# Two-layer transformer trunk: recurrent mixing, attention, memory attention and gated feed-forward

A Trainium2 kernel in Tile, and a series of changes to it. Each change is traced through the code, then its result is given.

The kernel runs a two-layer trunk over 512 positions: chunked recurrent heads and memory attention in the first layer, softmax attention and memory attention in the second, and a gated feed-forward after each. Generators for the phases are advanced by `weave` according to their costs, so the code order of the emitted instructions mixes several phases, and Tile adds the semaphores and hands out slots per tag. Most projections split fp32 operands into two F32R parts and sum three matmul products in PSUM. In `ffn`, units 0 to 5 run on unnormalised input while `normed` prepares `Nh`, `Nl`, `Mh` and `Ml`; later units go through `plain` or through `seven`, which uses seven block products in place of eight. The hidden units are then split into two parts by `halves` and contracted with `ffn_out` into `xT`.

## The kernel

This version passes the check below. Parts that the changes do not touch are left out, as marked.

~~~python
import math
from contextlib import ExitStack
import numpy as np
import concourse.bass as bass
import concourse.tile as tile
from concourse import mybir
from concourse._compat import with_exitstack
F32 = mybir.dt.float32
F32R = mybir.dt.float32r
AF = mybir.ActivationFunctionType
ALU = mybir.AluOpType
AX = mybir.AxisListType
I32 = mybir.dt.int32
PSUM = bass.MemoryType.PSUM
P = 128
S = 512
KD = 8
NPAIR = 6
NFF = 22
NMEM = 256
NCH = 8
RMS_EPS = 1e-6
LN_X_EPS = 64e-5
_VEC = [
# ... lines 25 to 33 left out
VOFF = {}
# ... lines 35 to 38 left out
NVEC = _o
_CST = [("ident", 128), ("ones_d", 2), ("blk1", 128), ("blkc", 128), ("hs1", 2), ("hsm", 2),
        ("m1", 128), ("i64", 64), ("x0", 128)]
COFF = {}
# ... lines 43 to 46 left out
NCST = _o
# ... lines 48 to 50 left out
    def put(name, a):
        o, n = COFF[name]
        c[:, o:o + n] = a
# ... lines 54 to 69 left out
def weave(gens, tc=None):
    live = [[g[0], float(g[1]), 0.0, 0.0, g[2] if len(g) > 2 else 0, None] for g in gens]
    now = 0.0
    while live:
# ... lines 74 to 86 left out
        if callable(y):
            e[5] = y
            continue
        cost, wait = y if isinstance(y, tuple) else (y, 0)
        now += cost
        e[2] += cost
        e[3] = now + wait
@with_exitstack
def trunk_kernel(ctx, tc, A, out):
    nc = tc.nc
    PE, V, SC, GP = nc.tensor, nc.vector, nc.scalar, nc.gpsimd
    cp = ctx.enter_context(tc.tile_pool(name="cp", bufs=1))
    wp = ctx.enter_context(tc.tile_pool(name="wp", bufs=3))
    dp = ctx.enter_context(tc.tile_pool(name="dp", bufs=1, space=bass.MemoryType.DRAM))
    banks = {}
    def open_banks(stack, **n):
        for k, b in n.items():
            banks[k] = stack.enter_context(tc.tile_pool(name="ps" + k, bufs=b, space=PSUM))
    open_banks(ctx, D=2)
    cst = cp.tile([P, NCST], F32, name="cst")
    vec = cp.tile([P, NVEC], F32, name="vec")
    r1h = cp.tile([P, KD, S], F32R, name="r1h", tag="r1h")
    r1l = cp.tile([P, KD, S], F32R, name="r1l", tag="r1l")
    acc = cp.tile([P, S], F32, name="acc")
    rho = cp.tile([P, S], F32, name="rho")
    rc = cp.tile([P, 4], F32, name="rc")
    def C(name, lo=0, n=None):
        o, w = COFF[name]
        return cst[:, o + lo:o + lo + (w if n is None else n)]
    def Vc(name, i):
        return vec[:, VOFF[name][0] + i:VOFF[name][0] + i + 1]
    def ps_d(shape=(P, S)):
        return banks["D"].tile(list(shape), F32, name="psd", tag="psd")
    def ps_s(shape=(P, S)):
        return banks["S"].tile(list(shape), F32, name="pss", tag="pss")
    def ps_l(shape=(P, S)):
        return banks["L"].tile(list(shape), F32, name="psl", tag="psl")
    def ps_f():
        return banks["F"].tile([P, S], F32, name="psf", tag="psf")
    def ups():
        return ps_s((P, 8, 64))
    def open_tmp(stack, n):
        banks["tmp"] = stack.enter_context(tc.tile_pool(name="ep", bufs=n))
    def tmp(dt=F32, shape=(P, S)):
        return banks["tmp"].tile(list(shape), dt, name="tmp", tag="tmp")
    lo_on = [0]
    def split_w(raw, n, src=None):
        hi = wp.tile([P, 1024], F32R, name="whi", tag="whi")
        lo = wp.tile([P, 1024], F32R, name="wlo", tag="wlo")
        SC.copy(hi[:, :n], raw)
        if src is not None:
            SC.activation(lo[:, :n], raw, AF.Copy, scale=-1.0)
            GP.dma_start(lo[:, :n], src, accum_op=ALU.add)
        else:
            V.tensor_tensor(lo[:, :n], raw, hi[:, :n], op=ALU.subtract)
        return hi, lo
    def load_w(src, n=1024, lo=None):
        raw = wp.tile([P, 1024], F32, name="wraw", tag="wraw", bufs=2)
        nc.sync.dma_start(raw[:, :n], src)
        return split_w(raw[:, :n], n, src if (lo_on[0] if lo is None else lo) else None)
    def mm3(ps, wh, wl, ah, al, start, stop):
        PE.matmul(ps, wh, ah, start=start, stop=False)
        PE.matmul(ps, wh, al, start=False, stop=False)
        PE.matmul(ps, wl, ah, start=False, stop=stop)
    K8 = list(range(8))
    dense_at = [None]
    def behind_dense():
        return tc.issue_after(dense_at[0].ins)
    def dense(ps, units, act, order=None, start=True, stop=True):
        ks = [(w, j, k) for w, kk in units for j, k in enumerate(kk)]
        if order is not None:
            ks = [next(q for q in ks if q[2] == k) for k in order]
        for n, ((wh, wl), j, k) in enumerate(ks):
            ah, al = act(k)
            PE.matmul(ps, wh[:, j * P:(j + 1) * P], ah, start=start and n == 0, stop=False)
            dense_at[0] = PE.matmul(ps, wh[:, j * P:(j + 1) * P], al, start=False, stop=False)
            yield 432
        for n, ((wh, wl), j, k) in enumerate(ks):
            dense_at[0] = PE.matmul(ps, wl[:, j * P:(j + 1) * P], act(k)[0], start=False,
                                    stop=stop and n == len(ks) - 1)
            if n % 2 or n == len(ks) - 1:
                yield 432 if n % 2 else 216
    def run(g):
        for y in g:
            assert not callable(y) or y()
    def pair_of(h_, l_):
        return lambda k: (h_[:, k], l_[:, k])
    def split_to(h_, l_, src):
        SC.copy(h_, src)
        V.tensor_tensor(l_, src, h_, op=ALU.subtract)
    def rsqrt_small(pool, a, n):
        r = pool.tile([P, 8], F32, name="rsq", tag="rsq")
        q = pool.tile([P, 8], F32, name="rsq2", tag="rsq2")
        V.tensor_scalar(r[:, :n].bitcast(I32), a.bitcast(I32), -0.5, 1597463007.0, op0=ALU.mult, op1=ALU.add)
        for _ in range(3):
            V.tensor_tensor(q[:, :n], r[:, :n], r[:, :n], op=ALU.mult)
            V.scalar_tensor_tensor(q[:, :n], q[:, :n], -0.5, a, op0=ALU.mult, op1=ALU.mult)
            V.scalar_tensor_tensor(r[:, :n], q[:, :n], 1.5, r[:, :n], op0=ALU.add, op1=ALU.mult)
        return r
    def norm_tile(src, m, gain, h_, l_):
        sq = acc if m == 0 else tmp()
        SC.activation(sq[:], src, AF.Square)
        if m:
            V.tensor_tensor(acc[:], acc[:], sq[:], op=ALU.add)
        if gain is not None:
            scaled_split(src, m, gain, h_, l_)
    def scaled_split(src, m, gain, h_, l_):
        return (SC.activation(h_[:, m], src, AF.Copy, scale=Vc(gain, m)),
                V.scalar_tensor_tensor(l_[:, m], src, Vc(gain, m), h_[:, m], op0=ALU.mult, op1=ALU.subtract))
    norm_at = [None]
    def norm_steps(acc_, rho_, n=4, rc_=None, tied=False):
# ... lines 198 to 203 left out
        a = cp.tile([P, 8], F32, name="rha", tag="rha")
# ... lines 205 to 216 left out
    def norm_rho(*args):
        run(norm_steps(*args))
    def mem_attention(l, score, cost, dst, pr_tile, pt_tile):
        prs, pts = {}, {}
        def rows(f, hh):
            st = cp.tile([P, 16], F32, name="mst", tag="mst", bufs=2)
# ... lines 223 to 239 left out
        def turn(f, hh):
            for kt in range(2):
                ps = ps_s()
                for qt in range(4):
                    o = (qt % 2) * 256 + kt * P
                    PE.transpose(ps[:, qt * P:(qt + 1) * P], prs[f, hh, qt // 2][:, o:o + P], C("ident"))
                yield 430
                t_ = pts[f, hh, kt] = pt_tile(f, hh, kt)
                SC.copy(t_, ps[:])
        def values(f):
            pso = ps_s()
            for kt in range(2):
                for hh in range(2):
                    hs = slice(hh * 64, hh * 64 + 64)
                    PE.matmul(pso[hs, :], vm[l][:, kt, (f * 2 + hh) * 64:(f * 2 + hh + 1) * 64], pts[f, hh, kt],
                              start=kt == 0, stop=kt == 1)
            yield 1720
            dst(f, pso)
# ... lines 258 to 267 left out
    def mem_cost(score):
        return 2 * (2 * (2 * score + 2 * 430) + 1720)
    def out_ahead(l, act, order, n, pre):
        for m in range(n):
            w = load_w(A["w_out"][l, m])
            ps = ps_d()
            pre.append((w, ps))
            yield from dense(ps[:], [(w, K8)], act, order=order, stop=False)
    def out_proj(l, act, gain, h_, l_, xT, order, pre=(), done=()):
        for m in range(KD):
            if m < len(pre):
                w, ps = pre[m]
                run(dense(ps[:], [(w, K8)], act, order=[k for k in order if k not in done], start=False))
            else:
                w = load_w(A["w_out"][l, m])
                ps = ps_f() if m in (2, 3) else ps_d()
                run(dense(ps[:], [(w, K8)], act, order=order))
            V.tensor_tensor(xT[:, m], xT[:, m], ps[:], op=ALU.add)
            norm_tile(xT[:, m], m, gain, h_, l_)
    PLAIN_RAW, BY_SEVEN = 6, (6, 7, 8, 10, 11, 12, 14, 15, 16, 18, 19)
    T1, T3, T2, T4 = range(4)
    def normed(k4, l, hp, xT, Nh, Nl, Mh, Ml):
        x2 = [tmp() for _ in range(2)]
        for u in range(2):
            k = k4 + 4 * u
            V.scalar_tensor_tensor(x2[u][:], xT[:, k], Vc(f"ln2_{l}", k), rho[:], op0=ALU.mult, op1=ALU.mult)
            split_to(Nh[:, k], Nl[:, k], x2[u][:])
        q = lambda i: x2[i // 2][:, i % 2 * 256:i % 2 * 256 + 256]
        su = hp.tile([P, 7, S], F32, name="raw", tag="raw", bufs=2)[:].rearrange("p a s -> p (a s)")[:, 0:1024]
        s_ = [su[:, i * 256:(i + 1) * 256] for i in range(4)]
        V.tensor_tensor(s_[T1], q(1), q(0), op=ALU.subtract)
        V.tensor_tensor(s_[T3], q(1), q(3), op=ALU.subtract)
        V.tensor_tensor(s_[T2], q(3), s_[T1], op=ALU.subtract)
        V.tensor_tensor(s_[T4], q(2), s_[T2], op=ALU.subtract)
        split_to(*(t[:, 2 * k4:2 * k4 + 2].rearrange("p a s -> p (a s)") for t in (Mh, Ml)), su)
    def ffn(l, hp, U, M, N, new_u, xT, after, last=None):
        (Uh, Ul), (Mh, Ml), (Nh, Nl) = U, M, N
        sp = hp.tile([P, 7, S], F32, name="sp", tag="sp")
        hid32 = {j: sp[:, j] for j in range(6)}
        def conv(g, j):
            c = tmp()
            SC.activation(c[:], g, AF.Identity, scale=Vc(f"cw2_{l}", j), bias=Vc(f"cb_{l}", j))
            conv_rest(c, g, j)
            return c
        def conv_rest(c, g, j):
            V.scalar_tensor_tensor(c[:, 1:S], g[:, 0:S - 1], Vc(f"cw1_{l}", j), c[:, 1:S], op0=ALU.mult, op1=ALU.add)
            V.scalar_tensor_tensor(c[:, 2:S], g[:, 0:S - 2], Vc(f"cw0_{l}", j), c[:, 2:S], op0=ALU.mult, op1=ALU.add)
            SC.activation(c[:], c[:], AF.Gelu)
        def plain(j, act, normed_):
            wg = load_w(A["ffn_in"][l, j, 0])
            wv = load_w(A["ffn_in"][l, j, 1])
            pg = ps_f()
            run(dense(pg[:], [(wg, K8)], act))
            pv = ps_f()
            run(dense(pv[:], [(wv, K8)], act))
            if normed_:
                c = conv(pg[:], j)
                V.tensor_tensor(hid32[j], pv[:], c[:], op=ALU.mult)
                return
            g = tmp()
            V.tensor_tensor(g[:], pg[:], rho[:], op=ALU.mult)
            c = conv(g[:], j)
            v = tmp()
            V.tensor_tensor(v[:], pv[:], rho[:], op=ALU.mult)
            V.tensor_tensor(hid32[j], v[:], c[:], op=ALU.mult)
        XN = lambda k0, h: [tuple(t[:, k0 + k, h * 256:h * 256 + 256] for t in (Nh, Nl)) for k in range(4)]
        XT = lambda i: [tuple(t[:, 2 * k + i // 2, i % 2 * 256:i % 2 * 256 + 256] for t in (Mh, Ml)) for k in range(4)]
        def prod(ps, w, x):
            (wh, wl), o = w
            for k in range(4):
                for n in range(2):
                    PE.matmul(ps, wh[:, o + k * P:o + k * P + P], x[k][n], start=k == n == 0, stop=False)
            for k in range(4):
                PE.matmul(ps, wl[:, o + k * P:o + k * P + P], x[k][0], start=False, stop=k == 3)
        def seven(j):
            raw = hp.tile([P, 7, S], F32, name="raw", tag="raw", bufs=2)
            g_, v_ = A["ffn_in"][l, j, 0], A["ffn_in"][l, j, 1]
            G1, S2, V2, G2, S3, S1, V1 = range(7)
            S4 = V1
            for o, src in ((V1, v_[:, 0:S]), (G1, g_[:, 0:S]), (V2, v_[:, S:2 * S]), (G2, g_[:, S:2 * S])):
                nc.sync.dma_start(raw[:, o], src)
            V.tensor_tensor(raw[:, S3:S1 + 1], raw[:, G1:V2 + 1:2], raw[:, V1:V1 + 1].to_broadcast([P, 2, S]), op=ALU.add)
            V.tensor_tensor(raw[:, S2], raw[:, S1], raw[:, G1], op=ALU.add)
            two = lambda o: split_w(raw[:, o:o + 2].rearrange("p a s -> p (a s)"), 1024)
            w_g1s2, w_s3s1, w_v2g2 = two(G1), two(S3), two(V2)
            V.tensor_tensor(raw[:, S4], raw[:, S2], raw[:, G2], op=ALU.add)
            w_s4 = split_w(raw[:, S4], S)
            h1, h2 = slice(0, 256), slice(256, 512)
            f1, f2, f3, f4 = (ps_f() for _ in range(4))
            g, c, v = tmp(), tmp(), tmp()
            prod(f1[:, h1], (w_g1s2, 0), XN(0, 0))
            SC.copy(g[:, h1], f1[:, h1])
            prod(f2[:, h1], (w_g1s2, S), XT(T2))
            V.tensor_tensor(g[:, h2], g[:, h1], f2[:, h1], op=ALU.subtract)
            prod(f1[:, h2], (w_s3s1, 0), XT(T3))
            V.tensor_tensor(c[:, h1], f1[:, h2], g[:, h2], op=ALU.subtract)
            prod(f3[:, h2], (w_s3s1, S), XT(T1))
            prod(f3[:, h1], (w_v2g2, 0), XT(T4))
            V.tensor_tensor(g[:, h2], g[:, h2], f3[:, h2], op=ALU.subtract)
            V.tensor_tensor(v[:].rearrange("p (a s) -> p a s", a=2), c[:, h1].unsqueeze(1).to_broadcast([P, 2, 256]),
                            f3[:].rearrange("p (a s) -> p a s", a=2), op=ALU.add)
            prod(f4[:, h1], (w_v2g2, S), XN(4, 0))
            prod(f4[:, h2], (w_s4, 0), XN(4, 1))
            V.tensor_tensor(g[:], g[:], f4[:], op=ALU.add)
            SC.activation(c[:], g[:], AF.Identity, scale=Vc(f"cw2_{l}", j), bias=Vc(f"cb_{l}", j))
            conv_rest(c, g[:], j)
            V.tensor_tensor(hid32[j], v[:], c[:], op=ALU.mult)
        hid = {}
        def halves(j, h, lo):
            hid[j] = h, lo
            split_to(h, lo, hid32[j])
        for j in range(PLAIN_RAW):
            plain(j, pair_of(Uh, Ul), False)
            if j < 4:
                normed(j, l, hp, xT, Nh, Nl, Mh, Ml)
        u32 = [new_u(i, F32) for i in range(2)]
        for j in range(6, NFF):
            hid32[j] = u32[(j - 6) // 8][:, (j - 6) % 8]
        for j in range(PLAIN_RAW, NFF):
            if j in BY_SEVEN:
                seven(j)
            else:
                plain(j, pair_of(Nh, Nl), True)
            if j == NFF - 2:
                hl = [hp.tile([P, 7, S], F32R, name="hl", tag="raw", bufs=2) for _ in range(2)]
                for k in range(8, 15):
                    halves(k, hl[0][:, k - 8], hl[1][:, k - 8])
# ... lines 395 to 397 left out
        sl = hp.tile([P, 7, S], F32R, name="sl", tag="sp")
        for k in range(15, NFF):
            halves(k, uh[:, k - 15], sl[:, k - 15])
        for m in range(KD):
            us = []
            for lo, n in ((8, 7), (0, 8), (15, 7)):
                us.append((load_w(A["ffn_out"][l, m][:, lo * P:(lo + n) * P], n * P), list(range(lo, lo + n))))
            if m == KD - 1 and last is not None:
                last(us, lambda k: hid[k])
                break
            ps = ps_d()
            run(dense(ps[:], us, lambda k: hid[k]))
            V.tensor_tensor(xT[:, m], xT[:, m], ps[:], op=ALU.add)
            after(m)
    top, bot = slice(0, 64), slice(64, 128)
    HS = (top, bot)
    actx = ExitStack()
    open_banks(actx, S=4, L=2)
    open_tmp(actx, 6)
    lp = actx.enter_context(tc.tile_pool(name="lp", bufs=1))
    kmT0 = lp.tile([P, 2, NMEM], F32, name="kmT0")
    vm0 = lp.tile([P, 2, 256], F32, name="vm0")
    vm = {0: vm0}
    kv1 = dp.tile([2, P, 2, 256], F32, name="kv1", tag="kv1")
    gsh = lp.tile([P, S], F32R, name="gsh")
    gsl = lp.tile([P, S], F32R, name="gsl")
    zw = lp.tile([P, S], F32R, name="zw")
    E = lp.tile([P, NCH, 65], F32, name="E")
    Tt3 = lp.tile([P, 3, NCH, 64], F32, name="Tt3")
    Tts = [Tt3[:, n_] for n_ in range(3)]
    om = lp.tile([P, 18], F32, name="om")
    blk1 = lp.tile([P, P], F32R, name="blk1")
    zs = lp.tile([P, S], F32R, name="zs")
    kneg = lp.tile([P, 6], F32, name="kneg")
    oka, kah = (lp.tile([P, 6], F32, name=n_) for n_ in ("oka", "kah"))
    aw0h = lp.tile([P, 12], F32, name="aw0h")
    Xs = [lp.tile([P, 8, 16], F32, name="Xs" + "ab"[n_]) for n_ in range(2)]
    kp = actx.enter_context(tc.tile_pool(name="kp", bufs=1))
    def kt_(name, shape=(P, S), bufs=None, dt=F32):
        if bufs is None:
            return kp.tile(list(shape), dt, name=name, tag=name)
        return kp.tile(list(shape), dt, name=name, tag=name, bufs=bufs)
    def flat(t, n):
        return t[:].rearrange("p a b c -> p (a b c)").rearrange("p (m s) -> p m s", m=n)
    def bc8(ap):
        return ap.unsqueeze(1).to_broadcast([P, 8, 64])
    def lora_load(idx):
        raw = wp.tile([P, 1024], F32, name="wraw", tag="wraw", bufs=2)
        nc.sync.dma_start(raw[:], A["lora"][idx])
        return raw
# ... lines 448 to 451 left out
    lraw = wp.tile([P, 1024], F32, name="wraw", tag="wraw", bufs=2)
# ... lines 453 to 458 left out
    kraw = wp.tile([P, 1024], F32, name="wraw", tag="wraw", bufs=2)
# ... lines 460 to 472 left out
    mrc = lp.tile([P, 4], F32, name="mrc")
    def lora_split(idx, raw, parts=1):
        hi, lo = zip(*((wp.tile([P, 1024], F32R, name="whi", tag="whi"), wp.tile([P, 1024], F32R, name="wlo", tag="wlo"))
# ... lines 476 to 542 left out
    def mem_kv():
        for l in range(2):
# ... lines 545 to 551 left out
            for u in range(2):
                wh, wl = load_w(A["w_memv"][l, u])
                for j in range(4):
                    k = u * 4 + j
                    for t in range(2):
# ... lines 557 to 559 left out
                        PE.matmul(pt, mh[:, k, ts], wh[:, ws], start=k == 0, stop=False)
                        PE.matmul(pt, ml[:, k, ts], wh[:, ws], start=False, stop=False)
                        PE.matmul(pt, mh[:, k, ts], wl[:, ws], start=False, stop=k == 7)
                    yield 650
            for t in range(2):
                SC.activation(vm_[:, t], ps[t][:, :256], AF.Copy, scale=mrc[:, t:t + 1])
            if l:
                nc.sync.dma_start(kv1[0], km)
                nc.sync.dma_start(kv1[1], vm_)
    MEMKV_COST = 2 * (16 * 648 + 8 * 650) + 600
    def c3(ap):
        return ap.rearrange("p (c t) -> p c t", c=NCH)
    I64 = COFF["i64"][0]
    def head_rsqrt(sq, sel, fix, bank, tied=False):
        ps = bank()
# ... lines 575 to 581 left out
        bc = tmp()
        V.tensor_copy(bc[:].rearrange("p (g c) -> p g c", c=64), r[:].unsqueeze(2).to_broadcast([P, 8, 64]))
        pt = bank()
        for t in range(4):
            PE.transpose(pt[:, t * P:(t + 1) * P], bc[:, t * P:(t + 1) * P], C("ident"))
        yield pt
    U = [(c, h, HS[h], HS[1 - h]) for c in range(NCH) for h in range(2)]
    MC = 16 * 80
    d2s = [dp.tile([2, 8, 2, 4, NCH, 32], F32, name="d2" + "ab"[n_], tag="d2" + "ab"[n_]) for n_ in range(2)]
    def prepare(i, T):
        weight = lambda j: load_w(A["wA"][i * 3 + j], lo=i > 1 or (i == 1 and j == 2))
        if i:
            T["w"] = weight(1)
        wa = kt_("wa", (P, 2, P))
        for h in range(2):
            nc.sync.dma_start(wa[HS[h]], A["wa2"][i].rearrange("p (a f) -> p a f", a=2))
        wah = kt_("wah", (P, 2, P), dt=F32R)
        wal = kt_("wal", (P, 2, P), dt=F32R)
        split_to(wah[:], wal[:], wa[:])
        pz = ps_s()
        pa = ps_s()
        PE.matmul(pz[:], wah[:, 0], zw[:], start=True, stop=False)
        PE.matmul(pa[:], wah[:, 1], zs[:], start=True, stop=False)
# ... lines 605 to 607 left out
        sig = tmp()
        SC.activation(sig[:], pz[:], AF.Tanh, scale=0.5, bias=aw0h[:, 6 + i:7 + i])
        V.tensor_scalar(sig[:], sig[:], 0.5, 0.5, op0=ALU.mult, op1=ALU.add)
        th = kt_("a")
        SC.activation(th[:], pa[:], AF.Tanh, scale=0.5, bias=aw0h[:, i:i + 1])
        def proj(j, nm, nxt):
            w = T.pop("w")
            if nxt is not None:
                T["w"] = weight(nxt)
            ps = ps_d()
            yield from dense(ps[:], [(w, K8)], hact)
            p_ = tmp()
            V.tensor_tensor(p_[:], ps[:], rho[:], op=ALU.mult)
            d = kt_("v", bufs=2) if nm == "v" else kt_("krv", bufs=2)
            SC.activation(d[:], p_[:], AF.Copy, scale=om[:, j * 6 + i:j * 6 + i + 1])
            V.scalar_tensor_tensor(d[:, 1:S], p_[:, 0:S - 1], Vc("mu_" + nm, i), d[:, 1:S], op0=ALU.mult, op1=ALU.add)
            T[nm] = d
        dE = kt_("dE", (P, NCH), bufs=3)
        Ei = kt_("Ei")
        KB = kt_("KB", (P, NCH, 3, 64), bufs=2)
        AR = kt_("AR", (P, NCH, 2, 64), bufs=2)
# ... lines 629 to 632 left out
        def decay():
            cum = tmp()
            V.tensor_tensor_scan(cum[:], acc[:], sig[:], 0.0, op0=ALU.mult, op1=ALU.add)
            SC.activation(E[:, :, 1:65], c3(cum[:]), AF.Exp, scale=-math.exp(-0.5))
            SC.copy(dE[:], E[:, :, 64])
            SC.activation(Ei[:], cum[:], AF.Exp, scale=math.exp(-0.5))
            yield 0
        def keys():
# ... lines 641 to 661 left out
            d1 = dp.tile([2, 4, NCH, 16, 16], F32, name="d1", tag="d1", bufs=2)
# ... lines 663 to 706 left out
        def bonus():
# ... lines 708 to 713 left out
            yield 0
            pb = ps_s()
            PE.matmul(pb[:], blk1[:], rkh[:], start=True, stop=False)
            PE.matmul(pb[:], blk1[:], rkl[:], start=False, stop=True)
# ... lines 718 to 730 left out
        V.tensor_tensor(bon[:], T["pb"][:], T["v"][:], op=ALU.mult)
        T.update(KB=KB, AR=AR, dE=dE, bon=bon, Tt=Tt)
    PREP_COST = 24 * 648 + 860 + 700 + 430 + MC + 430
    def front(i, T, nxt=None):
        v, KB, AR, Tt, Lc, Tc = c3(T["v"][:]), T["KB"], T["AR"], T["Tt"], T["Lc"], T["Tc"]
        ML = kt_("ML", (P, 2, NCH, 192), bufs=2)
        for c4 in range(2):
            ps = [ps_s((P, 4, 128)) for _ in range(2)]
            for c in range(4):
                cc = c4 * 4 + c
                for h in range(2):
                    PE.matmul(ps[h][:, c], KB[HS[h], cc, 1 - h:3 - h].rearrange("p s t -> p (s t)"),
                              AR[HS[h], cc].rearrange("p s t -> p (s t)"), start=True, stop=True)
            for h in range(2):
                V.tensor_tensor(ML[:, h, c4 * 4:c4 * 4 + 4, 0:128], ps[h][:],
                                C("m1").unsqueeze(1).to_broadcast([P, 4, 128]), op=ALU.mult)
            yield 1000
        Rq = kt_("Rq", (P, 8, 64), bufs=2)
        SC.copy(Rq[:], AR[:, :, 1, :])
        VT = kt_("VT", (P, 3, NCH, 64), bufs=2)
        def rows_kb():
            ps = [ups(), ups()]
            for c in range(8):
                for h in range(2):
                    PE.transpose(ps[h][:, c], KB[HS[h], c, 1 - h:3 - h].rearrange("p s t -> p (s t)"),
                                 cst[HS[h], I64:I64 + 64])
            for h in range(2):
                SC.copy(ML[:, h, :, 128:192], ps[h][:])
        def rows_av():
            ps = [ups(), ups()]
            for c in range(8):
                for h in range(2):
                    PE.matmul(ps[h][HS[h], c], AR[HS[h], c, 0], cst[HS[h], I64:I64 + 64], start=True, stop=True)
                for h in range(2):
                    PE.matmul(ps[h][HS[1 - h], c], v[HS[h], c], C("blkc", h * 64, 64)[HS[h]], start=True, stop=True)
            for h in range(2):
                SC.copy(VT[:, h], ps[h][:])
        rows_av()
        yield 1000
        rows_kb()
        yield 800
        if nxt is not None:
            yield lambda: "scores" in nxt
        else:
            yield 0, 9000
        def tied():
            order = ExitStack()
            for ins in (dense_at[0],) if nxt is None else (nxt["keys"], *nxt["scores"]):
                order.enter_context(tc.issue_after(ins.ins))
            return order
# ... lines 781 to 783 left out
        if nxt is None:
            tc.keep_in_program_order(tn)
        ps = ps_s((P, 8, 16))
        for c2 in range(0, 8, 2):
            with tied():
                for c in (c2, c2 + 1):
                    for u in range(4):
                        rw = slice(u * 32, u * 32 + 32)
                        PE.matmul(ps[rw, c], Lc[rw, c], Tc[rw, c, 16:32], start=True, stop=True,
                                  tile_position=(u * 32, u * 32))
            if c2 < 6:
                yield 200
        Y = kt_("Y", (P, NCH, 16))
        with tied():
            SC.copy(Y[:], ps[:])
            for u in range(4):
                rw = slice(u * 32, u * 32 + 32)
                tt = SC.copy(Tt[rw, :, u % 2 * 32:u % 2 * 32 + 32], Tc[rw])
                if nxt is None and u == 0:
                    tc.keep_in_program_order(tt)
        yield 200, 600
        ps = ps_s((P, 8, 16))
        for c in range(8):
            for u in range(4):
                rw = slice(u * 32, u * 32 + 16)
                PE.matmul(ps[rw, c], Tn[rw, c, 0:16], Y[rw, c], start=True, stop=True, tile_position=(u * 32, u * 32))
            if c in (1, 3, 5):
                yield 200
        for u in range(4):
            rw = slice(u * 32, u * 32 + 16)
            SC.copy(Tt[rw, :, u % 2 * 32 + 16:u % 2 * 32 + 32], ps[rw])
        yield 200
        T.update(Rq=Rq, ML=ML, VT=VT)
    FRONT_COST = 2 * 1000 + 1000 + 3 * 800
    def own_tiles():
        return (kt_("W", (P, 8, 64)), kt_("MQ", (P, 8, 128)), kt_("X", (P, 8, 32)), kt_("Tl", (P, NCH, 32)),
                kt_("g2h", (P, P), dt=F32R), kt_("g2l", (P, P), dt=F32R), ps_l)
    def other_tiles():
        ar = kt_("AR", (P, NCH, 2, 64), bufs=2)[:].rearrange("p c s t -> p (c s t)")
        part = lambda o, n: ar[:, o:o + 8 * n].rearrange("p (c t) -> p c t", c=8)
        mq = kt_("KB", (P, NCH, 3, 64), bufs=2)[:].rearrange("p c s t -> p (c s t)")[:, 0:1024]
        mq = mq.rearrange("p (c t) -> p c t", c=8)
        g = kt_("Lr", (P, 2, P), dt=F32R)
        return part(0, 64), mq, part(512, 32), part(768, 32), g[:, 0], g[:, 1], ps_d
    def back(i, T, dst, tiles=own_tiles, go=None):
        Rq, dE, bon, ML, VT, Tt = (T[n] for n in ("Rq", "dE", "bon", "ML", "VT", "Tt"))
        W, MQ, X5, Tl, g2h, g2l, bank = tiles()
        for lo in (slice(0, 32), slice(64, 96)):
            V.transpose(Tl[lo], Tt[lo, :, 0:32])
        ps = ups()
        for c, h, ap, vp in U:
            lo, hi_ = slice(h * 64, h * 64 + 32), slice(h * 64 + 32, h * 64 + 64)
            PE.matmul(ps[hi_, c, 0:32], ML[lo, h, c, 32:64], Tl[lo, c], start=True, stop=True,
                      tile_position=(h * 64, h * 64 + 32))
        for h in range(2):
            hi_ = slice(h * 64 + 32, h * 64 + 64)
            SC.copy(X5[hi_], ps[hi_, :, 0:32])
        yield 650
        ps = ups()
        for c, h, ap, vp in U:
            PE.matmul(ps[ap, c], ML[vp, h, c, 0:64], VT[vp, h, c], start=True, stop=True)
        SC.copy(VT[:, 2], ps[:])
        yield MC
        ps = ups()
        for c, h, ap, vp in U:
            lo, hi_ = slice(h * 64, h * 64 + 32), slice(h * 64 + 32, h * 64 + 64)
            PE.matmul(ps[lo, c, 0:32], X5[hi_, c], Tt[hi_, c, 32:64], start=True, stop=True,
                      tile_position=(h * 64 + 32, h * 64))
        for h in range(2):
            lo = slice(h * 64, h * 64 + 32)
            SC.copy(Tt[lo, :, 32:64], ps[lo, :, 0:32])
        yield 650, 400
        for c4 in (slice(0, 4), slice(4, 8)):
            ps = ps_s((P, 4, 2, 64))
            for c in range(c4.start, c4.stop):
                for h in range(2):
                    PE.matmul(ps[HS[h], c % 4], Tt[HS[h], c], VT[HS[h], h:3:2 - h, c], start=True, stop=True)
            SC.copy(W[:, c4], ps[:, :, 0])
            for h in range(2):
                SC.copy(VT[HS[h], h, c4], ps[HS[h], :, 1])
            yield 1100
        G, St = VT[:, 2], W
        yield 0, 300
        for c4 in (slice(0, 4), slice(4, 8)):
            ps = ps_s((P, 4, 128))
            for c in range(c4.start, c4.stop):
                for h in range(2):
                    PE.matmul(ps[HS[h], c % 4], W[HS[h], c], ML[HS[h], h, c, 64:192], start=True, stop=True)
            V.tensor_tensor(MQ[:, c4, 64:128], ps[:, :, 64:128], C("i64").unsqueeze(1).to_broadcast([P, 4, 64]), op=ALU.add)
            V.tensor_tensor(MQ[:, c4, 0:64], ps[:, :, 0:64], Rq[:, c4], op=ALU.add)
            yield 1100
        g2 = tmp(F32, (P, P))
        nc.sync.dma_start(g2, A["g2"][i])
        psg = ups()
        for c, h, ap, vp in U:
            PE.matmul(psg[ap, c], ML[:, h, c, 128:192], VT[:, h, c], start=True, stop=True)
        V.tensor_tensor(G, psg[:], dE[:].unsqueeze(2).to_broadcast([P, NCH, 64]), op=ALU.mult)
        SC.copy(St[:, 1], G[:, 0])
        yield MC
        psc = bank((P, 8, 64))
        psy = bank((P, 8, 64))
        for c in range(8):
            for h in range(2):
                PE.matmul(psy[HS[h], c], VT[:, h, c], ML[:, h, c, 64:128], start=c == 0, stop=False)
        yield 1700
        for c in range(8):
            if 0 < c < 7:
                for h in range(2):
                    PE.matmul(psc[HS[h], c], MQ[HS[h], c, 64:128], St[HS[h], c], start=True, stop=True)
                V.scalar_tensor_tensor(St[:, c + 1], psc[:, c], dE[:, c:c + 1], G[:, c], op0=ALU.mult, op1=ALU.add)
                yield 150
            if c:
                for h in range(2):
                    PE.matmul(psy[HS[h], c], St[HS[h], c], MQ[HS[h], c, 0:64], start=False, stop=c == 7)
                yield 150, (600 if c < 7 else 0)
        yc = tmp()
        SC.copy(yc[:], psy[:].rearrange("p c t -> p (c t)"))
        T["state"] = True
        sq = tmp()
        SC.activation(sq[:], yc[:], AF.Square)
        tc.keep_in_program_order(SC.copy(g2h[:], g2[:]))
        V.tensor_tensor(g2l[:], g2[:], g2h[:], op=ALU.subtract)
        yield 0, 1700
        hr = head_rsqrt(sq, "hsm", lambda o, p: V.tensor_scalar(o, p, LN_X_EPS, None, op0=ALU.add), ps_s)
        yield next(hr)
        pr_ = next(hr)
# ... lines 910 to 913 left out
        V.tensor_tensor(yc[:], yc[:], pr_[:], op=ALU.mult)
        SC.activation(yc[:], yc[:], AF.Identity, scale=Vc("lnx_w", i), bias=Vc("lnx_b", i))
        V.tensor_tensor(yc[:], yc[:], bon[:], op=ALU.add)
        dst(i, yc, pg)
        yield 1080
    BACK_COST = 2 * 650 + 2 * MC + 4 * 1100 + 1700 + 6 * 150 + 7 * 150 + 700 + 1080
    mixd = dp.tile([4, P, S], F32, name="mixd", tag="mixd")
    def dst_mix(i, yc, pg):
        V.tensor_tensor(yc[:], yc[:], pg[:], op=ALU.mult)
        if i < 4:
            nc.sync.dma_start(mixd[i], yc[:])
        else:
            split_to(r1h[:, i], r1l[:, i], yc[:])
    def q_mem(src, act, qm):
        for f in range(2):
            w = load_w(src(f))
            ps = ps_d()
            yield from dense(ps[:], [(w, K8)], act)
            V.scalar_tensor_tensor(qm[f], ps[:], 0.125, rho[:], op0=ALU.mult, op1=ALU.mult)
    def dst_mem(f, pso):
        SC.copy(r1h[:, 6 + f], pso[:])
        V.tensor_tensor(r1l[:, 6 + f], pso[:], r1h[:, 6 + f], op=ALU.subtract)
    def flush_mix():
        for m in range(4):
            t_ = tmp()
            with tc.issue_after(Ts[NPAIR - 1]["sent"].ins):
                nc.sync.dma_start(t_[:], mixd[m])
            split_to(r1h[:, m], r1l[:, m], t_[:])
            yield 1
    def chain(*gs_):
        for g in gs_:
            yield from g
    def lora_one():
        with tc.issue_after(norm_at[0].ins):
            *_, lw_ = lora_split(1, lora_load(1))
        yield from lora_pair(1, *lw_)
# ... lines 950 to 991 left out
    def score_a(ps, f, hh, qc):
        PE.matmul(ps, qmA[f][HS[hh], qc], kmT0[HS[hh], f], start=True, stop=True)
# ... lines 994 to 996 left out
    def later(ns):
        yield 0, ns
    def told(g, n):
        yield from g
        over.add(n)
    def ahead():
        yield lambda: "mem" in over and "state" in Ts[NPAIR - 1]
        yield from out_ahead(0, act1, AHEAD, 2, pre)
    AHEAD = [0, 1, 2, 3, 4, 6, 7]
# ... lines 1006 to 1014 left out
    mid = ctx.enter_context(tc.tile_pool(name="mid", bufs=1))
    xT = mid.tile([P, KD, S], F32, name="xT")
    r2h = mid.tile([P, KD, S], F32R, name="r2h")
    r2l = mid.tile([P, KD, S], F32R, name="r2l")
# ... lines 1019 to 1024 left out
    hp = fctx.enter_context(tc.tile_pool(name="hpA", bufs=1))
    def new_h(i, dt):
        return hp.tile([P, KD, S], dt, name="u" + "hl"[i], tag="u" + "hl"[i])
# ... lines 1028 to 1034 left out
    with ExitStack() as bctx:
        open_banks(bctx, S=6)
        open_tmp(bctx, 4)
        bp = bctx.enter_context(tc.tile_pool(name="bp", bufs=1))
        ap_ = bctx.enter_context(tc.tile_pool(name="ap", bufs=2))
        mixb = dp.tile([KD, P, S], F32, name="mixb", tag="mixb")
        kmT1, vm1 = (bp.tile([P, 2, 256], F32, name=n_) for n_ in ("kmT1", "vm1"))
        vm[1] = vm1
        nc.sync.dma_start(kmT1, kv1[0])
        nc.sync.dma_start(vm1, kv1[1])
        def put_aside(m, src):
            t_ = tmp()
            SC.copy(t_[:], src)
            nc.sync.dma_start(mixb[m], t_[:])
        def take_back(*ms):
            for m in ms:
                yield lambda: (m if m < 4 else f"m{m - 6}") in done
                t_ = tmp()
                nc.sync.dma_start(t_[:], mixb[m])
                split_to(r2h[:, m], r2l[:, m], t_[:])
                yield 1
# ... lines 1056 to 1058 left out
        LAG = 3
        UNITS = [0, 1, "m0", "m1", 2, 3, 4, 5]
        def after_unit(i, n):
            at = UNITS.index(i) - n
            return lambda: at < 0 or UNITS[at] in done
        def q_proj(i, T, unit=None):
            yield after_unit(i if unit is None else unit, 3)
            w = load_w(A["wB"][i])
            ps = ps_d()
            yield from dense(ps[:], [(w, K8)], act2)
            q = tmp()
            V.scalar_tensor_tensor(q[:], ps[:], 0.125, rho[:], op0=ALU.mult, op1=ALU.mult)
            qs = ap_.tile([P, 2, S], F32R, name="qs", tag="qs", bufs=3)
            for h in range(2):
                SC.copy(qs[HS[h], h], q[HS[h]])
                V.tensor_tensor(qs[HS[1 - h], h], q[HS[h]], qs[HS[h], h], op=ALU.subtract)
            T["q"] = qs
        def k_proj(i, T):
# ... lines 1077 to 1082 left out
            ks = ap_.tile([P, 2, S], F32R, name="ks", tag="ks")
            kl = ap_.tile([P, 2, S], F32R, name="kl", tag="kl")
# ... lines 1085 to 1091 left out
        def v_proj(g):
            yield lambda: g < 2 or 2 * g - 3 in done
            vS[g] = ap_.tile([P, 4, 256], F32, name="vS", tag="vS")
# ... lines 1095 to 1108 left out
        def attention(i, T):
            yield lambda: "k" in T and i // 2 in vS
            qs, (ks, kl) = T["q"], T["k"]
            big = [ap_.tile([P, S], F32, name="big", tag="big", bufs=3) for hh in range(2)]
# ... lines 1113 to 1115 left out
            pts = [ap_.tile([P, 4, S], F32, name="ptT", tag="ptT", bufs=3) for hh in range(2)]
            sbs = {}
            def rows(hh, qt):
                n = (qt + 1) * P
                st = ap_.tile([P, 4], F32, name="st", tag="st", bufs=6)
# ... lines 1121 to 1125 left out
                sb = sbs[hh, qt] = ap_.tile([P, S], F32, name="sb", tag="sb", bufs=4)
# ... lines 1127 to 1131 left out
            def turn(hh, qt):
                n = (qt + 1) * P
                pst_ = ps_s()
                for kt in range(qt + 1):
                    PE.transpose(pst_[:, kt * P:(kt + 1) * P], sbs[hh, qt][:, kt * P:(kt + 1) * P], C("ident"))
                yield n * 0.85
                SC.copy(pts[hh][:, 0:qt + 1, qt * P:(qt + 1) * P], pst_[:, :n].rearrange("p (a b) -> p a b", b=P))
# ... lines 1139 to 1157 left out
        ATT_COST = 2 * 1280 * 1.7 + 2300
# ... lines 1159 to 1162 left out
        def pt_tile(f, hh, kt):
            if f not in ptB:
                ptB[f] = ap_.tile([P, 4, S], F32, name="ptT", tag="ptT", bufs=3)
            return ptB[f][:, hh * 2 + kt]
        Tm = [{}, {}]
        def mem_qk(f):
            yield from q_proj(6 + f, Tm[f], f"m{f}")
            yield after_unit(f"m{f}", 2)
            ks = ap_.tile([P, 2, S], F32R, name="ks", tag="ks")
            kl = ap_.tile([P, 2, S], F32R, name="kl", tag="kl")
            for h in range(2):
                SC.copy(ks[HS[h], h, :NMEM], kmT1[HS[h], f])
                SC.copy(ks[HS[1 - h], h, :NMEM], kmT1[HS[h], f])
                for rows_ in HS:
                    V.tensor_tensor(kl[rows_, h, :NMEM], kmT1[HS[h], f], ks[HS[h], h, :NMEM], op=ALU.subtract)
            Tm[f]["k"] = ks, kl
        def score_b(ps, f, hh, qc):
            ks, kl = Tm[f]["k"]
            PE.matmul(ps, Tm[f]["q"][:, hh, qc], ks[:, hh, :NMEM], start=True, stop=False)
            PE.matmul(ps, Tm[f]["q"][:, hh, qc], kl[:, hh, :NMEM], start=False, stop=True)
        def dst_memb(f, pso):
            put_aside(6 + f, pso[:])
            done.add(f"m{f}")
        def wait_for(c):
            yield c
        memB = mem_attention(1, score_b, 430, dst_memb,
                             lambda hh, q2: ap_.tile([P, S], F32, name="sb", tag="sb", bufs=4), pt_tile)
        pre = []
        att = [attention(i, Tb[i]) for i in range(NPAIR)]
        weave([(chain(*att[:2], wait_for(lambda: "k" in Tm[1]), memB, *att[2:]), NPAIR * ATT_COST + mem_cost(430)),
               (chain(*qk(1), mem_qk(0), mem_qk(1), v_proj(1), *qk(2), *qk(3), v_proj(2), q_proj(4, Tb[4]),
                      q_proj(5, Tb[5]), take_back(0, 1), k_proj(4, Tb[4]), take_back(2, 6, 7), k_proj(5, Tb[5]),
# ... lines 1195 to 1197 left out
    with ExitStack() as fctx:
        open_banks(fctx, S=2, F=4)
        open_tmp(fctx, 6)
        hp = fctx.enter_context(tc.tile_pool(name="hpB", bufs=1))
        out_proj(1, act2, "ln2_1", r1h, r1l, xT, [0, 1, 2, 6, 7, 3, 4, 5], pre, [0, 1, 2, 6, 7, 3])
        norm_rho(acc, rho[:])
        def after(m):
            norm_tile(xT[:, m], m, None, None, None)
            SC.activation(xT[:, m], xT[:, m], AF.Copy, scale=Vc("ln_f", m))
        def finish(us, hid):
            m = KD - 1
            hts = (slice(0, 256), slice(256, 512))
            def half(u):
                ps = pss[u] = ps_d((P, 256))
                yield from dense(ps[:], us, lambda k: tuple(t[:, hts[u]] for t in hid(k)))
            def store(u):
# ... lines 1214 to 1223 left out
                for g in range(0, KD, 4):
                    o = wp.tile([P, 1024], F32, name="wraw", tag="wraw", bufs=2)
# ... lines 1226 to 1233 left out
        def new_r1(i, dt):
            return cp.tile([P, KD, S], dt, name=("r1h", "r1l")[i], tag=("r1h", "r1l")[i])
        nh_, nl_ = (hp.tile([P, KD, S], F32R, name=n_, tag=n_) for n_ in ("nh", "nl"))
        ffn(1, hp, (r1h, r1l), (r2h, r2l), (nh_, nl_), new_r1, xT, after, finish)
def _wtile(w, nf=P):
    nk = w.shape[0] // P
    nm = w.shape[1] // nf
    return np.ascontiguousarray(w.reshape(nk, P, nm, nf).transpose(2, 1, 0, 3).reshape(nm, P, nk * nf))
def _vtile(w):
    n = w.shape[1] // 256
    return np.ascontiguousarray(w.reshape(2, 4, P, n, 256).transpose(3, 0, 2, 1, 4).reshape(n, 2, P, 1024))
def _cols(v):
    return v.reshape(-1, P).T
def layout(i):
    g = {k: np.asarray(v) for k, v in i.items()}
    A = {}
# ... lines 1250 to 1287 left out
def kernel(**inputs):
# ... lines 1289 to 1292 left out
    A = layout(inputs)
    nc = _bacc.Bacc("TRN2", target_bir_lowering=False, num_devices=1)
    arrays, aps = {}, {}
    for name, a in A.items():
        arrays[f"in_{name}_dram"] = a
        aps[name] = nc.dram_tensor(f"in_{name}_dram", a.shape, _mybir.dt.from_np(a.dtype), kind="ExternalInput").ap()
    out = nc.dram_tensor("out_0_dram", (P, KD, S), F32, kind="ExternalOutput").ap()
# ... lines 1300 to 1305 left out
~~~

## The check

Each version is built for the chip and then run in the instruction-level simulator with its race detector on. The run must end, and the outputs must be finite and agree with the reference within bounds. A version can fail by a data race (a PSUM bank conflict among them), a semaphore race, a deadlock, NaN or inf, wrong values, a read of memory that it has not written, or a refusal by the build. The simulator fills memory that was never written with NaN and refuses most reads of bytes that still belong to an earlier tile. Tile gives a tile its slot at its first write; tiles of one tag take their slots in the order in which the code first writes them, while other ready work may be reordered; a deadlock over slots is found when the kernel is built.

## Change 1, to the kernel above

~~~diff
--- before.py
+++ after.py
@@ -284,7 +284,7 @@
                 run(dense(ps[:], [(w, K8)], act, order=order))
             V.tensor_tensor(xT[:, m], xT[:, m], ps[:], op=ALU.add)
             norm_tile(xT[:, m], m, gain, h_, l_)
-    PLAIN_RAW, BY_SEVEN = 6, (6, 7, 8, 10, 11, 12, 14, 15, 16, 18, 19)
+    PLAIN_RAW, BY_SEVEN = 6, tuple(range(6, 22))
     T1, T3, T2, T4 = range(4)
     def normed(k4, l, hp, xT, Nh, Nl, Mh, Ml):
         x2 = [tmp() for _ in range(2)]
~~~

The change extends `BY_SEVEN` to every unit from 6 to 21, so units 9, 13, 17, 20 and 21 go through `seven` instead of `plain`. Two things are to be checked: whether `Mh` and `Ml` still hold what `XT` reads when the added units run, and whether every `raw` tile that `seven` writes can get a slot of tag `raw` beside the two `hl` tiles.

`normed` fills `Mh` and `Ml` for `j < 4` in the first loop, before any call of `seven`. `seven(j)` writes `raw`, split weights, PSUM tiles, `g`, `c`, `v` and `hid32[j]`, and unit 19 already reads the pair through `XT` in this loop. Units 9, 13, 17, 20 and 21 read the same columns, so the operands are in place.

Tag `raw` has `bufs=2`. After unit 20, `if j == NFF - 2:` is true, and `halves` for units 8 to 14 writes two `hl` tiles, which take both slots. `seven(21)` then needs a slot for its first DMA into `raw`.

Both `hl` tiles are read by `dense(ps[:], us, lambda k: hid[k])` at each `m`. `ps_d` has two banks, so `m` = 2 needs the bank of `m` = 0, freed once `xT` has taken that sum. That sum includes `hid[21]`, split from `hid32[21]`, which `seven(21)` computes from `raw`. `raw` waits for `hl`, `hl` for the sum, the sum for `raw`: nothing can move.

Verdict: it deadlocks.

Result: the version deadlocked.

~~~text
DeadlockException: Deadlock detected!
Tile wraw_7812 (needed by I-7813, InstDMACopy from kernel.py::145) is waiting for a slot of tag 'wraw' (without tag= or offset=, a tile's tag is its name) of pool 'wp' (bufs=2); all of that tag's slots are held by wraw_7800, wraw_7806.
Tile uh_7784 (needed by I-7786, InstTensorCopy from kernel.py::175) is waiting for a slot of tag 'uh' (without tag= or offset=, a tile's tag is its name) of pool 'hpA' (bufs=1); all of that tag's slots are held by uh_5734.
Tile raw_7642 (needed by I-7643, InstDMACopy from kernel.py::348) is waiting for a slot of tag 'raw' (without tag= or offset=, a tile's tag is its name) of pool 'hpA' (bufs=2); all of that tag's slots are held by hl_7626, hl_7627.
If the tiles on a line above must be live at the same time, raise bufs= for their tag or give some of them another tag.
[cut]
~~~

## Change 2, to the kernel above

~~~diff
--- before.py
+++ after.py
@@ -284,7 +284,7 @@
                 run(dense(ps[:], [(w, K8)], act, order=order))
             V.tensor_tensor(xT[:, m], xT[:, m], ps[:], op=ALU.add)
             norm_tile(xT[:, m], m, gain, h_, l_)
-    PLAIN_RAW, BY_SEVEN = 6, (6, 7, 8, 10, 11, 12, 14, 15, 16, 18, 19)
+    PLAIN_RAW, BY_SEVEN = 6, tuple(range(6, 22))
     T1, T3, T2, T4 = range(4)
     def normed(k4, l, hp, xT, Nh, Nl, Mh, Ml):
         x2 = [tmp() for _ in range(2)]
@@ -332,43 +332,52 @@
             V.tensor_tensor(hid32[j], v[:], c[:], op=ALU.mult)
         XN = lambda k0, h: [tuple(t[:, k0 + k, h * 256:h * 256 + 256] for t in (Nh, Nl)) for k in range(4)]
         XT = lambda i: [tuple(t[:, 2 * k + i // 2, i % 2 * 256:i % 2 * 256 + 256] for t in (Mh, Ml)) for k in range(4)]
-        def prod(ps, w, x):
+        def prod(ps, w, x, start=True, stop=True):
             (wh, wl), o = w
             for k in range(4):
                 for n in range(2):
-                    PE.matmul(ps, wh[:, o + k * P:o + k * P + P], x[k][n], start=k == n == 0, stop=False)
+                    PE.matmul(ps, wh[:, o + k * P:o + k * P + P], x[k][n], start=start and k == n == 0, stop=False)
             for k in range(4):
-                PE.matmul(ps, wl[:, o + k * P:o + k * P + P], x[k][0], start=False, stop=k == 3)
+                PE.matmul(ps, wl[:, o + k * P:o + k * P + P], x[k][0], start=False, stop=stop and k == 3)
         def seven(j):
             raw = hp.tile([P, 7, S], F32, name="raw", tag="raw", bufs=2)
             g_, v_ = A["ffn_in"][l, j, 0], A["ffn_in"][l, j, 1]
-            G1, S2, V2, G2, S3, S1, V1 = range(7)
+            second = A["ffn_in"][l, j].rearrange("a p s -> p a s")[:, :, S:2 * S]
+            G1, S2, G2, V2, S3, S1, V1 = range(7)
             S4 = V1
-            for o, src in ((V1, v_[:, 0:S]), (G1, g_[:, 0:S]), (V2, v_[:, S:2 * S]), (G2, g_[:, S:2 * S])):
+            nc.sync.dma_start(raw[:, G2:V2 + 1], second)
+            for o, src in ((V1, v_[:, 0:S]), (G1, g_[:, 0:S])):
                 nc.sync.dma_start(raw[:, o], src)
-            V.tensor_tensor(raw[:, S3:S1 + 1], raw[:, G1:V2 + 1:2], raw[:, V1:V1 + 1].to_broadcast([P, 2, S]), op=ALU.add)
+            flat2 = lambda o: raw[:, o:o + 2].rearrange("p a s -> p (a s)")
+            hi = wp.tile([P, 1024], F32R, name="whi", tag="whi")
+            lo = wp.tile([P, 1024], F32R, name="wlv", tag="wraw", bufs=2)
+            SC.copy(hi[:], flat2(G2))
+            SC.activation(lo[:], flat2(G2), AF.Copy, scale=-1.0)
+            GP.dma_start(lo[:].rearrange("p (a s) -> p a s", a=2), second, accum_op=ALU.add)
+            w_g2v2 = hi, lo
+            V.tensor_tensor(raw[:, S3:S1 + 1], raw[:, G1:V2 + 1:3], raw[:, V1:V1 + 1].to_broadcast([P, 2, S]), op=ALU.add)
             V.tensor_tensor(raw[:, S2], raw[:, S1], raw[:, G1], op=ALU.add)
-            two = lambda o: split_w(raw[:, o:o + 2].rearrange("p a s -> p (a s)"), 1024)
-            w_g1s2, w_s3s1, w_v2g2 = two(G1), two(S3), two(V2)
-            V.tensor_tensor(raw[:, S4], raw[:, S2], raw[:, G2], op=ALU.add)
+            two = lambda o: split_w(flat2(o), 1024)
+            w_g1s2, w_s3s1 = two(G1), two(S3)
+            V.scalar_tensor_tensor(raw[:, S4], raw[:, S2], -1.0, raw[:, G2], op0=ALU.mult, op1=ALU.subtract)
             w_s4 = split_w(raw[:, S4], S)
             h1, h2 = slice(0, 256), slice(256, 512)
-            f1, f2, f3, f4 = (ps_f() for _ in range(4))
+            f1, f2, f3 = (ps_f() for _ in range(3))
             g, c, v = tmp(), tmp(), tmp()
-            prod(f1[:, h1], (w_g1s2, 0), XN(0, 0))
+            prod(f1[:, h1], (w_g1s2, 0), XN(0, 0), True, False)
             SC.copy(g[:, h1], f1[:, h1])
             prod(f2[:, h1], (w_g1s2, S), XT(T2))
             V.tensor_tensor(g[:, h2], g[:, h1], f2[:, h1], op=ALU.subtract)
-            prod(f1[:, h2], (w_s3s1, 0), XT(T3))
-            V.tensor_tensor(c[:, h1], f1[:, h2], g[:, h2], op=ALU.subtract)
-            prod(f3[:, h2], (w_s3s1, S), XT(T1))
-            prod(f3[:, h1], (w_v2g2, 0), XT(T4))
-            V.tensor_tensor(g[:, h2], g[:, h2], f3[:, h2], op=ALU.subtract)
+            prod(f2[:, h2], (w_s3s1, 0), XT(T3))
+            V.tensor_tensor(c[:, h1], f2[:, h2], g[:, h2], op=ALU.subtract)
+            prod(f3[:, h2], (w_s3s1, S), XT(T1), True, False)
+            prod(f3[:, h1], (w_g2v2, S), XT(T4), False, False)
             V.tensor_tensor(v[:].rearrange("p (a s) -> p a s", a=2), c[:, h1].unsqueeze(1).to_broadcast([P, 2, 256]),
                             f3[:].rearrange("p (a s) -> p a s", a=2), op=ALU.add)
-            prod(f4[:, h1], (w_v2g2, S), XN(4, 0))
-            prod(f4[:, h2], (w_s4, 0), XN(4, 1))
-            V.tensor_tensor(g[:], g[:], f4[:], op=ALU.add)
+            prod(f1[:, h1], (w_g2v2, 0), XN(4, 0), False, True)
+            SC.copy(g[:, h1], f1[:, h1])
+            prod(f3[:, h2], (w_s4, 0), XN(4, 1), False, True)
+            V.tensor_tensor(g[:, h2], g[:, h2], f3[:, h2], op=ALU.subtract)
             SC.activation(c[:], g[:], AF.Identity, scale=Vc(f"cw2_{l}", j), bias=Vc(f"cb_{l}", j))
             conv_rest(c, g[:], j)
             V.tensor_tensor(hid32[j], v[:], c[:], op=ALU.mult)
~~~

The change sends units 6 to 21 through a `seven` that accumulates products in three PSUM tiles and forms one low weight part by accumulating DMA. Two things are to be checked: whether the `start` flags in `f1` and `f3` make each half overwrite or add as its sum requires, and whether the `raw` and `hl` tiles obtain slots of tag `raw` in the order written.

In `f1`, the first product starts with `True` and fills `h1`; `SC.copy(g[:, h1], f1[:, h1])` reads it, and the `w_g2v2` product with `False, True` adds to it. In `f3`, `XT(T1)` starts in `h2`. The Trainium skill's page "PSUM — Partial Sum Buffer" says a starting matmul clears the written bits of the whole 2 KiB bank, so `XT(T4)` without a start overwrites `h1`, while the later `w_s4` product finds `h2` written and adds. `v` reads `f3` before that. `S4` is negated and `f3` subtracted, so the signs agree, and the `start` flags overwrite or add as each sum requires.

Tag `raw` has two slots. At `j` = 20, `if j == NFF - 2:` writes two `hl` tiles and both slots are taken. Unit 21 is now in `BY_SEVEN`, and `nc.sync.dma_start(raw[:, G2:V2 + 1], second)` needs a third.

The last `hl` readers are the `ffn_out` matmuls. With two `psd` banks, those for `m` = 2 follow the finished sum of `m` = 0, which contains `hid[21]`. That needs `hid32[21]`, hence the `raw` tile still waiting. The circle is closed.

Verdict: it deadlocks.

Result: the version deadlocked.

~~~text
DeadlockException: Deadlock detected!
Tile uh_7768 (needed by I-7770, InstTensorCopy from kernel.py::175) is waiting for a slot of tag 'uh' (without tag= or offset=, a tile's tag is its name) of pool 'hpA' (bufs=1); all of that tag's slots are held by uh_5734.
Tile raw_7627 (needed by I-7628, InstDMACopy from kernel.py::348) is waiting for a slot of tag 'raw' (without tag= or offset=, a tile's tag is its name) of pool 'hpA' (bufs=2); all of that tag's slots are held by hl_7611, hl_7612.
If the tiles on a line above must be live at the same time, raise bufs= for their tag or give some of them another tag.
  line 1309, in kernel: with _tile.TileContext(nc) as tc:
~~~

## Change 3, to the kernel above

~~~diff
--- before.py
+++ after.py
@@ -284,7 +284,7 @@
                 run(dense(ps[:], [(w, K8)], act, order=order))
             V.tensor_tensor(xT[:, m], xT[:, m], ps[:], op=ALU.add)
             norm_tile(xT[:, m], m, gain, h_, l_)
-    PLAIN_RAW, BY_SEVEN = 6, (6, 7, 8, 10, 11, 12, 14, 15, 16, 18, 19)
+    PLAIN_RAW, BY_SEVEN = 6, tuple(range(6, 22))
     T1, T3, T2, T4 = range(4)
     def normed(k4, l, hp, xT, Nh, Nl, Mh, Ml):
         x2 = [tmp() for _ in range(2)]
@@ -342,14 +342,22 @@
         def seven(j):
             raw = hp.tile([P, 7, S], F32, name="raw", tag="raw", bufs=2)
             g_, v_ = A["ffn_in"][l, j, 0], A["ffn_in"][l, j, 1]
-            G1, S2, V2, G2, S3, S1, V1 = range(7)
+            second = A["ffn_in"][l, j].rearrange("a p s -> p a s")[:, :, S:2 * S]
+            G1, S2, G2, V2, S3, S1, V1 = range(7)
             S4 = V1
-            for o, src in ((V1, v_[:, 0:S]), (G1, g_[:, 0:S]), (V2, v_[:, S:2 * S]), (G2, g_[:, S:2 * S])):
+            nc.sync.dma_start(raw[:, G2:V2 + 1], second)
+            for o, src in ((V1, v_[:, 0:S]), (G1, g_[:, 0:S])):
                 nc.sync.dma_start(raw[:, o], src)
-            V.tensor_tensor(raw[:, S3:S1 + 1], raw[:, G1:V2 + 1:2], raw[:, V1:V1 + 1].to_broadcast([P, 2, S]), op=ALU.add)
+            pair = lambda o: raw[:, o:o + 2].rearrange("p a s -> p (a s)")
+            hi = wp.tile([P, 1024], F32R, name="whi", tag="whi")
+            lo = wp.tile([P, 1024], F32R, name="wlv", tag="wraw", bufs=2)
+            SC.copy(hi[:], pair(G2))
+            SC.activation(lo[:], pair(G2), AF.Copy, scale=-1.0)
+            GP.dma_start(lo[:].rearrange("p (a s) -> p a s", a=2), second, accum_op=ALU.add)
+            w_g2v2 = hi, lo
+            V.tensor_tensor(raw[:, S3:S1 + 1], raw[:, G1:V2 + 1:3], raw[:, V1:V1 + 1].to_broadcast([P, 2, S]), op=ALU.add)
             V.tensor_tensor(raw[:, S2], raw[:, S1], raw[:, G1], op=ALU.add)
-            two = lambda o: split_w(raw[:, o:o + 2].rearrange("p a s -> p (a s)"), 1024)
-            w_g1s2, w_s3s1, w_v2g2 = two(G1), two(S3), two(V2)
+            w_g1s2, w_s3s1 = split_w(pair(G1), 1024), split_w(pair(S3), 1024)
             V.tensor_tensor(raw[:, S4], raw[:, S2], raw[:, G2], op=ALU.add)
             w_s4 = split_w(raw[:, S4], S)
             h1, h2 = slice(0, 256), slice(256, 512)
@@ -362,11 +370,11 @@
             prod(f1[:, h2], (w_s3s1, 0), XT(T3))
             V.tensor_tensor(c[:, h1], f1[:, h2], g[:, h2], op=ALU.subtract)
             prod(f3[:, h2], (w_s3s1, S), XT(T1))
-            prod(f3[:, h1], (w_v2g2, 0), XT(T4))
+            prod(f3[:, h1], (w_g2v2, S), XT(T4))
             V.tensor_tensor(g[:, h2], g[:, h2], f3[:, h2], op=ALU.subtract)
             V.tensor_tensor(v[:].rearrange("p (a s) -> p a s", a=2), c[:, h1].unsqueeze(1).to_broadcast([P, 2, 256]),
                             f3[:].rearrange("p (a s) -> p a s", a=2), op=ALU.add)
-            prod(f4[:, h1], (w_v2g2, S), XN(4, 0))
+            prod(f4[:, h1], (w_g2v2, 0), XN(4, 0))
             prod(f4[:, h2], (w_s4, 0), XN(4, 1))
             V.tensor_tensor(g[:], g[:], f4[:], op=ALU.add)
             SC.activation(c[:], g[:], AF.Identity, scale=Vc(f"cw2_{l}", j), bias=Vc(f"cb_{l}", j))
@@ -388,7 +396,7 @@
                 seven(j)
             else:
                 plain(j, pair_of(Nh, Nl), True)
-            if j == NFF - 2:
+            if j == NFF - 1:
                 hl = [hp.tile([P, 7, S], F32R, name="hl", tag="raw", bufs=2) for _ in range(2)]
                 for k in range(8, 15):
                     halves(k, hl[0][:, k - 8], hl[1][:, k - 8])
~~~

The change sends units 6 to 21 through `seven`, builds `w_g2v2` with an accumulating DMA, and fills `hl` after unit `NFF - 1`. Two things are to be checked: whether `lo`, in a slot of tag `wraw`, holds `second` minus `hi` before `prod` reads it, and whether both `hl` tiles get slots of tag `raw` without any later `raw` tile needing one.

`second` delivers gate then value, so `raw` index 2 is `G2` and index 3 is `V2`; offsets 0 and `S` of `w_g2v2` name them in `prod`. `SC.activation(lo[:], pair(G2), AF.Copy, scale=-1.0)` writes minus the same F32R rounding that `hi` holds, and `GP.dma_start` adds `second`, giving `second` minus `hi`. Activation, DMA and matmuls touch one tile, so Tile orders them. Each unit takes one of the two `wraw` slots and frees it after its `V2` and `G2` products.

Four `whi` tiles per unit share three slots: the one for `w_s4` waits until one of the other three is released. The first two products finish with `w_g1s2` and need nothing from `w_s4`, so that wait ends.

`hl` is written after unit 21, the last of `range(PLAIN_RAW, NFF)`. The two `raw` slots then belong to units 20 and 21, whose readers are the sums and splits inside `seven`; none reads `hl`. Both slots come back, `halves` reads finished units 8 to 14, and the loop asks for no further `raw` tile.

Verdict: it passes the check.

Result: the version passed the check.

## Change 4, to the kernel above

This one passes the check and is taken as given; a later change starts from it.

~~~diff
--- before.py
+++ after.py
@@ -587,6 +587,17 @@
         yield pt
     U = [(c, h, HS[h], HS[1 - h]) for c in range(NCH) for h in range(2)]
     MC = 16 * 80
+    EVEN, ODD = [0, 2, 4, 6], [1, 3, 5, 7]
+    def slot(c, h):
+        return h ^ (c & 1)
+    def four():
+        for c2 in range(4):
+            for par in range(2):
+                for h in range(2):
+                    c = c2 * 2 + par
+                    yield c, c2, par, h, slot(c, h)
+    def par_of(t, par):
+        return t.rearrange("p (a e) t -> p a e t", e=2)[:, :, par]
     d2s = [dp.tile([2, 8, 2, 4, NCH, 32], F32, name="d2" + "ab"[n_], tag="d2" + "ab"[n_]) for n_ in range(2)]
     def prepare(i, T):
         weight = lambda j: load_w(A["wA"][i * 3 + j], lo=i > 1 or (i == 1 and j == 2))
~~~

## Change 5, on top of change 3

~~~diff
--- before.py
+++ after.py
@@ -396,7 +396,7 @@
                 seven(j)
             else:
                 plain(j, pair_of(Nh, Nl), True)
-            if j == NFF - 1:
+            if j == NFF - 2:
                 hl = [hp.tile([P, 7, S], F32R, name="hl", tag="raw", bufs=2) for _ in range(2)]
                 for k in range(8, 15):
                     halves(k, hl[0][:, k - 8], hl[1][:, k - 8])
~~~

The change moves the allocation of the two `hl` tiles and the `halves` calls for units 8 to 14 from after unit `NFF - 1` to after unit `NFF - 2`. Two things are to be checked: whether `hid32[8]` to `hid32[14]` are complete when `halves` reads them, and whether the `raw` tile of the last `seven` can get a slot of tag `raw`.

`halves(k, ...)` for `k` from 8 to 14 reads `u32[0]` columns 2 to 7 and `u32[1]` column 0. Each column is written by the last line of `seven(k)`, and at `j` = 20 all seven of those calls stand earlier in the code, so the inputs are complete.

The version it starts from sends every unit from 6 to 21 through `seven`, each with a tile of tag `raw`, `bufs=2`. The slots are now first written in the order unit 19, unit 20, `hl[0]`, `hl[1]`, unit 21. The two `hl` tiles therefore hold both slots when `nc.sync.dma_start(raw[:, G2:V2 + 1], second)` of `seven(21)` asks for one.

An `hl` slot returns only after its last read in the `ffn_out` loop. Each `m` reads both tiles, and with `open_banks(ctx, D=2)` the `ps` of `m` = 2 needs the one of `m` = 0 consumed. That sum includes unit 21: `hid[21]` comes from `hid32[21]`, which `seven(21)` forms from its `raw` weights. Its DMA waits for `hl`, and `hl` waits for its result, so the schedule cannot be completed.

Verdict: it deadlocks.

Result: the version deadlocked.

~~~text
DeadlockException: Deadlock detected!
Tile uh_7784 (needed by I-7786, InstTensorCopy from kernel.py::175) is waiting for a slot of tag 'uh' (without tag= or offset=, a tile's tag is its name) of pool 'hpA' (bufs=1); all of that tag's slots are held by uh_5734.
Tile raw_7642 (needed by I-7643, InstDMACopy from kernel.py::348) is waiting for a slot of tag 'raw' (without tag= or offset=, a tile's tag is its name) of pool 'hpA' (bufs=2); all of that tag's slots are held by hl_7626, hl_7627.
If the tiles on a line above must be live at the same time, raise bufs= for their tag or give some of them another tag.
  line 1308, in kernel: with _tile.TileContext(nc) as tc:
~~~

## Change 6, on top of change 4

~~~diff
--- before.py
+++ after.py
@@ -768,14 +768,25 @@
             for h in range(2):
                 SC.copy(ML[:, h, :, 128:192], ps[h][:])
         def rows_av():
-            ps = [ups(), ups()]
-            for c in range(8):
+            ev = [ps_s((P, 4, 128)) for _ in range(2)]
+            for c2 in range(4):
                 for h in range(2):
-                    PE.matmul(ps[h][HS[h], c], AR[HS[h], c, 0], cst[HS[h], I64:I64 + 64], start=True, stop=True)
+                    PE.matmul(ev[h][HS[h], c2, 0:64], AR[HS[h], c2 * 2, 0], cst[HS[h], I64:I64 + 64], start=True, stop=True)
                 for h in range(2):
-                    PE.matmul(ps[h][HS[1 - h], c], v[HS[h], c], C("blkc", h * 64, 64)[HS[h]], start=True, stop=True)
+                    PE.matmul(ev[h][HS[1 - h], c2, 0:64], v[HS[h], c2 * 2], C("blkc", h * 64, 64)[HS[h]],
+                              start=True, stop=True)
             for h in range(2):
-                SC.copy(VT[:, h], ps[h][:])
+                SC.copy(par_of(VT[:, h], 0), ev[h][:, :, 0:64])
+            od = ps_s((P, 2, 4, 64))
+            for c2 in range(4):
+                for h in range(2):
+                    PE.matmul(od[HS[h], h, c2], AR[HS[h], c2 * 2 + 1, 0], cst[HS[h], I64:I64 + 64],
+                              start=True, stop=True)
+                for h in range(2):
+                    PE.matmul(od[HS[h], 1 - h, c2], v[HS[h], c2 * 2 + 1], C("blkc", h * 64, 64)[HS[h]],
+                              start=True, stop=True)
+            for n in range(2):
+                SC.copy(par_of(VT[:, n], 1), od[:, n])
         rows_av()
         yield 1000
         rows_kb()
@@ -864,25 +875,24 @@
             lo = slice(h * 64, h * 64 + 32)
             SC.copy(Tt[lo, :, 32:64], ps[lo, :, 0:32])
         yield 650, 400
-        for c4 in (slice(0, 4), slice(4, 8)):
-            ps = ps_s((P, 4, 2, 64))
-            for c in range(c4.start, c4.stop):
-                for h in range(2):
-                    PE.matmul(ps[HS[h], c % 4], Tt[HS[h], c], VT[HS[h], h:3:2 - h, c], start=True, stop=True)
-            SC.copy(W[:, c4], ps[:, :, 0])
-            for h in range(2):
-                SC.copy(VT[HS[h], h, c4], ps[HS[h], :, 1])
-            yield 1100
+        ps = [ps_s((P, 4, 2, 64)) for _ in range(2)]
+        for c, c2, par, h, u in four():
+            PE.matmul(ps[par][HS[u], c2], Tt[HS[h], c], VT[HS[h], h:3:2 - h, c], start=True, stop=True)
+        for par in range(2):
+            SC.copy(par_of(W, par), ps[par][:, :, 0])
+            for u in range(2):
+                SC.copy(par_of(VT[HS[u], u], par), ps[par][HS[u], :, 1])
+        yield 1100
         G, St = VT[:, 2], W
-        yield 0, 300
-        for c4 in (slice(0, 4), slice(4, 8)):
-            ps = ps_s((P, 4, 128))
-            for c in range(c4.start, c4.stop):
-                for h in range(2):
-                    PE.matmul(ps[HS[h], c % 4], W[HS[h], c], ML[HS[h], h, c, 64:192], start=True, stop=True)
-            V.tensor_tensor(MQ[:, c4, 64:128], ps[:, :, 64:128], C("i64").unsqueeze(1).to_broadcast([P, 4, 64]), op=ALU.add)
-            V.tensor_tensor(MQ[:, c4, 0:64], ps[:, :, 0:64], Rq[:, c4], op=ALU.add)
-            yield 1100
+        yield 0, 900
+        ps = [ps_s((P, 4, 128)) for _ in range(2)]
+        for c, c2, par, h, u in four():
+            PE.matmul(ps[par][HS[h], c2], W[HS[u], c], ML[HS[u], h, c, 64:192], start=True, stop=True)
+        for par in range(2):
+            V.tensor_tensor(par_of(MQ[:, :, 64:128], par), ps[par][:, :, 64:128],
+                            C("i64").unsqueeze(1).to_broadcast([P, 4, 64]), op=ALU.add)
+            V.tensor_tensor(par_of(MQ[:, :, 0:64], par), ps[par][:, :, 0:64], par_of(Rq, par), op=ALU.add)
+        yield 1100
         g2 = tmp(F32, (P, P))
         nc.sync.dma_start(g2, A["g2"][i])
         psg = ups()
~~~

The change regroups products in `rows_av` and `back` by even and odd chunk, placing some odd-chunk results in the other head's partition half. Two things are to be checked: whether for odd chunks the rows of `VT` and `W` match in head and quantity the `ML` rows they multiply, and whether the `S` pool can supply the tiles `ev`, `od` and the `ps` pairs without a cyclic wait.

For even chunks `ev[h]` still puts `v` of head `h` in `VT[HS[1 - h], h, c]`. For odd chunks `od[HS[h], 1 - h, c2]` takes it, so head `h` now lies in `VT[HS[h], 1 - h, c]`. In `back`, the unchanged `PE.matmul(ps[ap, c], ML[vp, h, c, 0:64], VT[vp, h, c], start=True, stop=True)` has `vp` = `HS[1 - h]`. At odd `c` that address holds `v` of head `1 - h`, multiplied by head `h`'s `ML` rows. `VT[:, 2]` is wrong in four of eight chunks.

`W` adds a second fault: its odd chunks meet `ML[HS[u], h, c, 64:192]` with `u` = `1 - h`, rows that `front` fills from `KB` slot 2 or 0, where rows `HS[h]` come from slot 1. The `VT[:, 2]` product is emitted earlier, so it is met first.

The `S` pool has four banks. `ev` and `od` need three, each `ps` pair two, and their evacuations stand before the next `yield`, so no wait closes. The kernel runs to its end with the heads' values exchanged in odd chunks.

Verdict: it gives wrong values.

Result: the version gave wrong values.

~~~text
output 0 (1, 512, 1024): relative error 6.275e-01 (under 2e-2 is asked for); farthest at (0, 484, 122): -6.97666597366333 for 26.82297706604004
~~~
